# A change to a kernel

A Trainium2 kernel in Tile. Each change is traced through the code before it is run; then its result is given, and at the end why.

## The inputs

From the reference program:

~~~python
D_MODEL = 1024
BATCH = 1
SEQ = 2048
DEPTH = 2
CHUNK = 64
TM_HEAD = 64
TM_WIDTH = D_MODEL // 2
TM_HEADS = TM_WIDTH // TM_HEAD
TM_DECAY_RANK = 64
TM_AICL_RANK = 64
TM_LN_EPS = 64e-5
SC_WIDTH = D_MODEL // 2
SC_KERNEL = 3
CF_WIDTH = D_MODEL // 2
CF_KERNEL = 31
SSD_HEAD = 64
SSD_WIDTH = D_MODEL // 2
SSD_HEADS = SSD_WIDTH // SSD_HEAD
SSD_STATE = 128
SSD_GROUPS = 2
SSD_HPG = SSD_HEADS // SSD_GROUPS
SSD_CONV = 4
SSD_XBC = SSD_WIDTH + 2 * SSD_GROUPS * SSD_STATE
TM_COLS = 4 * TM_WIDTH + TM_DECAY_RANK + TM_AICL_RANK
SC_COLS = 4 * SC_WIDTH
EVEN_COLS = TM_COLS + SC_COLS
CF_COLS = 3 * CF_WIDTH
SSD_COLS = SSD_WIDTH + SSD_XBC + SSD_HEADS
ODD_COLS = CF_COLS + SSD_COLS
NORM_EPS = 1e-6
kernel_name = "hybrid_rwkv7_shortconv_conformer_ssd_trunk"
_first_inputs = setup_inputs
_narrow_inputs = setup_inputs
~~~

The reference program's inputs, by name, type and shape:

~~~text
x: float32 [1, 2048, 1024]
c: float32 [1, 1024]
ada_w: float32 [2, 1024, 3072]
ada_b: float32 [2, 3072]
norm_pre: float32 [2, 1024]
norm_post: float32 [2, 1024]
ev_w_in: float32 [1, 1024, 4224]
ev_w_out: float32 [1, 1024, 1024]
tm_mu: float32 [1, 2176]
tm_w0: float32 [1, 512]
tm_w2: float32 [1, 64, 512]
tm_a0: float32 [1, 512]
tm_a2: float32 [1, 64, 512]
tm_k_k: float32 [1, 8, 64]
tm_k_a: float32 [1, 8, 64]
tm_r_k: float32 [1, 8, 64]
tm_lnx_g: float32 [1, 512]
tm_lnx_b: float32 [1, 512]
sc_conv_w: float32 [1, 3, 512]
od_w_in: float32 [1, 1024, 3080]
od_w_out: float32 [1, 1024, 1024]
cf_conv_w: float32 [1, 31, 512]
cf_conv_b: float32 [1, 512]
cf_ln_g: float32 [1, 512]
cf_ln_b: float32 [1, 512]
ssd_conv_w: float32 [1, 4, 1024]
ssd_conv_b: float32 [1, 1024]
ssd_dt_bias: float32 [1, 8]
ssd_a_log: float32 [1, 8]
ssd_d: float32 [1, 8]
ssd_norm_g: float32 [1, 512]
~~~

## The kernel

This version passes the check below. Parts that the changes do not touch are left out, as marked.

~~~python
from contextlib import ExitStack
from copy import copy
import numpy as np
import concourse.bass as bass
import concourse.tile as tile
from concourse import mybir
from concourse._compat import with_exitstack
F32 = mybir.dt.float32
F32R = mybir.dt.float32r
BF16 = mybir.dt.bfloat16
AF = mybir.ActivationFunctionType
ALU = mybir.AluOpType
AX = mybir.AxisListType
PSUM = bass.MemoryType.PSUM
DRAM = bass.MemoryType.DRAM
P = 128
D = 1024
KT = D // P
HALF = 1024
BL = 512
CH = 64
TM_TILES = 17
DECAY = 0.5 * float(np.exp(-0.5))
_COLS = [
# ... lines 25 to 28 left out
_OFF = {}
# ... lines 30 to 33 left out
NCOL = _n
_CONST = [("ident", 128), ("maskbd", 128), ("onesbd", 128), ("tri", 128), ("parity", 2), ("xinit", 512)]
_COFF = {}
# ... lines 37 to 40 left out
NCONST = _n - 512
# ... lines 42 to 56 left out
class Job:
    def __init__(self, src, evac, pre=None, mm=None, split=None):
        self.src, self.evac, self.pre, self.mm, self.split = src, evac, pre, mm, split
class Clock:
    def __init__(self):
        self.now, self.chain = 0.0, 0.0
        self.t = dict.fromkeys("VAGD", 0.0)
# ... lines 64 to 82 left out
    def lag(self, eng):
        return self.t[eng] - self.now
class Metered:
    def __init__(self, engine, name, clock):
        self.engine, self.name, self.clock = engine, name, clock
    def __getattr__(self, op):
        f = getattr(self.engine, op)
        def call(*args, **kw):
            self.clock.spend(self.name, op, args, kw)
            return f(*args, **kw)
        return call
class Core:
    def __init__(self, nc, clock):
        self.vector, self.scalar, self.gpsimd = (Metered(e, n, clock) for e, n in ((nc.vector, "V"), (nc.scalar, "A"), (nc.gpsimd, "G")))
        self.tensor, self.sync = Metered(nc.tensor, "P", clock), Metered(nc.sync, "D", clock)
class Feed:
    def __init__(self, trunk, order):
        self.trunk, self.jobs = trunk, list(dict.fromkeys(job for job, _, _ in order))
        self.raw, self.w = [], {}
    def fetch(self):
        if self.jobs and len(self.raw) < 2:
            self.raw.append((self.jobs[0], self.trunk.raw(self.jobs.pop(0).src)))
    def prepare(self):
        if self.raw and len(self.w) < 2:
            job, r = self.raw.pop(0)
            self.w[job] = (job.split or self.trunk.split_w)(r)
class Trunk:
    def __init__(self, ctx, tc, I, out, T, dbg=None):
        self.clock, self.due, self.rings, self.inuse = Clock(), {}, {}, set()
        self.ctx, self.tc, self.nc, self.I, self.out, self.T = ctx, tc, Core(tc.nc, self.clock), I, out, T
        self.NH = T // HALF
        self.quick, self.ev, self.aux, self.bg, self.post, self.tail, self.urgent, self.slow = ([] for _ in range(8))
        self.held, self.act_free, self.waiting = False, 2, 0
        self.gated, self.lag, self.pace, self.slack = True, LAG, PACE[0], SLACK[0]
        self.h, self.wo = {}, {}
        nc = self.nc
        pool = lambda n, b, **k: ctx.enter_context(tc.tile_pool(name=n, bufs=b, **k))
        self.const = pool("const", 1)
        self.act = pool("act", 2)
        self.wp = pool("wp", 4)
        self.xp = pool("xp", 2)
        self.small = pool("small", 3)
        self.pp = pool("pp", 3, space=PSUM)
        self.tr = pool("tr", 2, space=PSUM)
        self.ch = pool("ch", 1, space=PSUM)
        self.yps = pool("yps", 2, space=PSUM)
        self.dram = pool("dram", 1, space=DRAM)
    def step(self, queue):
        held = False
        if queue:
            gen, c = queue[0], self.clock
            lag = self.lag[0 if queue is self.bg else 1 if queue is self.ev or queue is self.quick else 2 if queue is not self.slow else 3]
            if self.gated and (self.due.get(gen, 0) > c.now or c.lag("V") > lag or c.lag("A") > 2 * lag or c.lag("G") > 4 * lag):
                return self.held
            c.chain = 0.0
            try:
                held = next(gen)
                self.due[gen] = c.chain and c.chain + self.slack[queue is self.bg]
            except StopIteration:
                self.due.pop(gen, None)
                queue.pop(0)
            c.chain = 0.0
        return held
    def evacuate(self, job, bl, ps):
        rest = job.evac(bl, ps)
        if rest is not None:
            while next(rest, None) == "blocked":
                yield
            self.waiting -= 1
            yield
            yield from rest
        else:
            self.waiting -= 1
            yield
    def side(self):
        if self.urgent and not self.held:
            self.step(self.urgent)
        else:
            self.held = self.step(self.slow)
    def tick(self):
        for queue in (self.bg, self.quick, self.ev, self.aux, self.post, self.tail):
            self.step(queue)
        self.side()
    def wait(self):
        self.clock.now += 0.2
        self.tick()
    def drain(self, *queues):
        while any(queues):
            self.wait()
    def ready(self, made, key):
        while key not in made:
            self.wait()
        return made[key]
    def take(self, name, shape, bufs=1, busy=None):
        ring = self.rings.setdefault((id(self.t) if name != "tr" else 0, name), [])
        while len(ring) >= bufs and id(ring[-bufs]) in self.inuse:
            yield busy
        t = self.tr.tile(shape, F32, name=name) if name == "tr" else self.t.tile(shape, F32, name=name, bufs=bufs)
        ring.append(t)
        self.inuse.add(id(t))
        return t
    def now(self, steps):
        while True:
            try:
                next(steps)
            except StopIteration as e:
                return e.value
            self.wait()
    def pause(self, n):
        for _ in range(1 if self.gated else n):
            yield
    def free(self, t):
        self.inuse.remove(id(t))
    def col(self, name, a=0, b=None):
        lo, hi = _OFF[name]
        return self.cp[:, lo + a:(hi if b is None else lo + b)]
    def cst(self, name):
        lo, hi = _COFF[name]
        return self.cc[:, lo:hi]
    def setup(self):
        nc, I = self.nc, self.I
        self.cp = self.const.tile([P, NCOL], F32, name="cp")
        nc.sync.dma_start(out=self.cp, in_=I["cols"])
        self.cc = self.const.tile([P, NCONST], F32, name="cc")
        nc.scalar.dma_start(out=self.cc, in_=I["consts"][:, :NCONST])
        self.ident = self.cst("ident")
        d = self.const.tile([P, 80], F32, name="derived")
        self.derived = d
        n = [0]
        def take(w):
            n[0] += w
            return d[:, n[0] - w:n[0]]
        V = nc.vector
# ... lines 216 to 232 left out
        self.carry = self.const.tile([P, 17 + 8], F32, name="carry")
        V.memset(self.carry, 0.0)
        self.ones = self.const.tile([P, P], F32, name="ones")
        V.memset(self.ones, 1.0)
        self.nhalf = self.const.tile([P, 8], F32, name="nhalf")
        V.memset(self.nhalf, -0.5)
        self.gp = {}
        self.mod = [self.const.tile([P, 24], F32, name=f"mod{l}") for l in range(2)]
        self.gs = [self.const.tile([P, 16], F32, name=f"gs{l}") for l in range(2)]
        self.yready = [0, 0]
        NBLK = self.T // BL
        self.y = [[self.dram.tile([P, KT, BL], F32, name=f"y{l}_{b}") for b in range(NBLK)] for l in range(2)]
        self.x1 = [self.dram.tile([P, D], F32, name=f"x1_{t}") for t in range(self.T // P)]
    def mod_tile(self, l, j, r):
        nc = self.nc
        m = self.mod[l][:, j:j + 1]
        nc.vector.scalar_tensor_tensor(out=r, in0=r, scalar=0.5, in1=self.cact, op0=ALU.mult, op1=ALU.mult, accum_out=m)
        nc.vector.tensor_tensor(out=m, in0=m, in1=self.col("ada_b", 24 * l + j, 24 * l + j + 1), op=ALU.add)
        if 8 <= j < 16:
            nc.vector.scalar_tensor_tensor(out=self.gs[l][:, j - 8:j - 7], in0=m, scalar=1.0,
                                           in1=self.col("norm_pre", 8 * l + j - 8, 8 * l + j - 7), op0=ALU.add, op1=ALU.mult)
        if j >= 16:
            nc.vector.tensor_tensor(out=self.gs[l][:, j - 8:j - 7], in0=m, in1=self.col("norm_post", 8 * l + j - 16, 8 * l + j - 15),
                                    op=ALU.mult)
    def modulation(self, l, tiles, spread):
        for j in tiles:
            r = self.raw(self.I["ada_w"][l, j], "h")
            for _ in range(spread):
                yield True
            self.mod_tile(l, j, r)
            yield
    def gate_row(self, l):
        nc = self.nc
        V = nc.vector
        gs = self.gs[l]
        dg = self.xp.tile([P, 8, P], F32, name="h")
        V.tensor_tensor(out=dg, in0=self.ident.unsqueeze(1).broadcast_to([P, 8, P]),
                        in1=gs[:, 8:16].unsqueeze(2).broadcast_to([P, 8, P]), op=ALU.mult)
        gp = self.const.tile([P, D], F32, name="gp")
        for hb in range(2):
            ps = yield from self.take("tr", [P, BL], 2)
            for q in range(4):
                nc.tensor.matmul(ps[:, q * P:(q + 1) * P], lhsT=self.ones, rhs=dg[:, hb * 4 + q], start=True, stop=True)
            V.tensor_copy(gp[:, hb * BL:(hb + 1) * BL], ps)
            self.free(ps)
            yield True
        self.gp[l] = gp
    def raw(self, src, tag="x", pool=None, bufs=2):
        r = (pool or self.xp).tile([P, D], F32, name=tag, bufs=bufs)
        self.nc.sync.dma_start(out=r if len(src.shape) == 2 else r.rearrange("p (k t) -> p k t", k=src.shape[1]), in_=src)
        return r
    def split(self, hi, lo, raw, eng=None):
        self.nc.scalar.copy(out=hi, in_=raw)
        (eng or self.nc.gpsimd).tensor_tensor(out=lo, in0=raw, in1=hi.bitcast(F32), op=ALU.subtract)
    def split_w(self, r, pool=None, bufs=4):
        w = []
        for z in range(2):
            t = (pool or self.wp).tile([P, 2, BL], F32R, name="w", bufs=bufs)
            self.split(t[:, 0], t[:, 1], r[:, z * BL:(z + 1) * BL])
            w.append(t)
        return lambda i, k: w[k // 4][:, i, (k % 4) * P:(k % 4 + 1) * P]
    def proj_part(self, ps, w, a, k):
        for i, j in ((0, 0), (0, 1), (1, 0)):
            self.nc.tensor.matmul(ps, lhsT=w(i, k), rhs=a[:, j, k * BL:(k + 1) * BL],
                                  start=(k == 0 and i + j == 0), stop=(k == KT - 1 and i == 1))
            yield
    def proj(self, ps, w, a):
        n = 0
        for k in range(KT):
            for _ in self.proj_part(ps, w, a, k):
                n += 1
                if n % self.pace == 0:
                    self.tick()
    def run_jobs(self, order, l, hooks, feed=None, begun=()):
        feed = feed or Feed(self, order[len(begun):])
        more = lambda n, i: any(o[i] == order[n][i] for o in order[n + 1:])
        if not feed.w:
            feed.fetch()
            feed.fetch()
            feed.prepare()
        for n, (job, bl, b) in enumerate(order):
            hooks.get(n, lambda: None)()
            if n < len(begun):
                if job.pre:
                    job.pre(bl)
                self.waiting += 1
                self.ev.append(self.evacuate(job, bl, begun[n]))
                continue
            if job not in feed.w:
                feed.prepare()
            a = self.ready(self.h, (l, b))
            if job.pre:
                job.pre(bl)
            while self.waiting > 2:
                self.wait()
            ps = self.pp.tile([P, BL], F32, name="pp")
            feed.prepare()
            feed.fetch()
            (job.mm or self.proj)(ps, feed.w[job], a)
            if not more(n, 0):
                del feed.w[job]
            if not more(n, 2):
                self.act_free += 1
            self.waiting += 1
            self.ev.append(self.evacuate(job, bl, ps))
            if len(self.ev) == 1:
                self.step(self.ev)
    def norm_rows(self, x):
        nc = self.nc
        ss = self.small.tile([P, 1], F32, name="ss")
        ss2 = self.small.tile([P, 2], F32, name="ss2")
        sq = yield from self.take("tA", [P, BL], busy=True)
        for z in range(2):
            nc.scalar.activation(out=sq, in_=x[:, z * BL:(z + 1) * BL], func=AF.Square, accum_out=ss2[:, z:z + 1])
        self.free(sq)
        nc.vector.tensor_tensor(out=ss, in0=ss2[:, 0:1], in1=ss2[:, 1:2], op=ALU.add)
        self.rstd(ss, D, 1e-6)
        nc.scalar.mul(out=x, in_=x, mul=ss)
    def to_columns(self, l, a, xs, d0, nd, off, eng=None):
        nc = self.nc
        n = len(xs) * P
        ps = yield from self.take("tr", [P, BL], 2, True)
        for dd in range(nd):
            for q, x in enumerate(xs):
                nc.tensor.transpose(out=ps[:, dd * n + q * P:dd * n + (q + 1) * P], in_=x[:, (d0 + dd) * P:(d0 + dd + 1) * P],
                                    identity=self.ident)
        for dd in range(nd):
            d = d0 + dd
            tmp = yield from self.take("yo", [P, n], 2, True)
            nc.scalar.activation(out=tmp, in_=ps[:, dd * n:(dd + 1) * n], func=AF.Identity,
                                 scale=self.gs[l][:, d:d + 1], bias=self.mod[l][:, d:d + 1])
            o = slice(d * BL + off, d * BL + off + n)
            nc.scalar.copy(out=a[:, 0, o], in_=tmp)
            (eng or nc.vector).tensor_tensor(out=a[:, 1, o], in0=tmp, in1=a.bitcast(F32)[:, 0, o], op=ALU.subtract)
            self.free(tmp)
        self.free(ps)
    def x_rows(self, l, t, x):
        self.nc.sync.dma_start(out=x, in_=self.I["x"][t * P:(t + 1) * P] if l == 0 else self.x1[t])
        return x
    def hblock(self, l, b, spread=1, late=None):
        a = None
        for half in range(2):
            if half and late:
                xs = ahead
            else:
                xs = [self.x_rows(l, b * 4 + half * 2 + q, self.xp.tile([P, D], F32, name="h")) for q in range(2)]
            if late and not half and l == 0:
                ahead = [self.x_rows(l, b * 4 + 2 + q, late()) for q in range(2)]
            for _ in range(spread):
                yield True
            for x in xs:
                yield from self.norm_rows(x)
            if late and not half and l:
                ahead = [self.x_rows(l, b * 4 + 2 + q, late()) for q in range(2)]
            for _ in range(spread):
                yield True
            if a is None:
                while not self.act_free:
                    yield True
                a = self.act_tile()
            for g in range(4):
                yield from self.to_columns(l, a, xs, 2 * g, 2, half * 256)
                for _ in range(spread):
                    yield True
        self.h[l, b] = a
    def act_tile(self):
        self.act_free -= 1
        return self.act.tile([P, 2, KT * BL], F32R, name="act")
    def first_block(self, srcs):
        nc, t = self.nc, self.t
        c = t.tile([1, D], F32, name="c")
        nc.sync.dma_start(out=c, in_=self.I["c"])
        xs = [self.x_rows(0, q, t.tile([P, D], F32, name="x0", bufs=4)) for q in range(4)]
        load = lambda src, name, bufs: self.raw(src, name, t, bufs)
        r, raws, ws = {}, [], []
        for d in range(KT):
            for j in (8 + d, d):
                r[j] = load(self.I["ada_w"][0, j], "ada", 9)
            if d < len(srcs):
                raws.append(load(srcs[d], "raw", len(srcs)))
        crow = []
        for z in range(2):
            ps = self.pp.tile([P, BL], F32, name="pp")
            nc.tensor.matmul(ps, lhsT=self.ones[0:1], rhs=c[:, z * BL:(z + 1) * BL], start=True, stop=True)
            crow.append(ps)
        self.cact = self.const.tile([P, D], F32, name="gp")
        for z in range(2):
            o = self.cact[:, z * BL:(z + 1) * BL]
            nc.scalar.activation(out=o, in_=crow[z], func=AF.Tanh, scale=0.5)
            nc.vector.scalar_tensor_tensor(out=o, in0=o, scalar=1.0, in1=crow[z], op0=ALU.add, op1=ALU.mult)
        for x in xs:
            yield from self.norm_rows(x)
        a = self.act_tile()
        pss, done = [self.pp.tile([P, BL], F32, name="pp") for _ in srcs], [0] * len(srcs)
        def products(end):
            for n, w in enumerate(ws):
                for k in range(done[n], end):
                    list(self.proj_part(pss[n], w, a, k))
                done[n] = end
        for d in range(KT):
            for j in (8 + d, d):
                self.mod_tile(0, j, r[j])
            yield from self.to_columns(0, a, xs, d, 1, 0, nc.vector if d == KT - 1 else nc.gpsimd)
            products(d)
            if raws:
                ws.append(self.split_w(raws.pop(0), t, 2 * len(srcs)))
        products(KT)
        self.h[0, 0] = a
        self.begun = pss
    def rstd(self, ss, n, eps):
        nc = self.nc
        nc.gpsimd.tensor_scalar(out=ss, in0=ss, scalar1=1.0 / n, scalar2=eps, op0=ALU.mult, op1=ALU.add)
        nc.gpsimd.tensor_tensor(out=ss, in0=ss, in1=self.nhalf[:, 0:1], op=ALU.pow)
    def w_out(self, l, dh, spread=0):
        w = None
        for k in range(0, KT, 2):
            s = slice(k * BL, (k + 2) * BL)
            r = self.raw(self.I["w_out"][l, dh][:, s], "h")
            for _ in range(spread):
                yield True
            if w is None:
                while not self.act_free:
                    yield True
                w = self.act_tile()
            self.split(w[:, 0, s], w[:, 1, s], r, self.nc.vector)
            self.wo[l, dh] = w
            for kk in (k, k + 1):
                self.wo[l, dh, kk] = w
            yield
    def out_proj(self, l, order, hooks):
        nc = self.nc
        V = nc.vector
        gp = self.ready(self.gp, l)
        tiles = list(range(self.T // P))
        y, raws, pss, uses, ticks = {}, {}, {}, [0, 0], 0
        def fetch():
            if tiles and not raws:
                t = tiles.pop(0)
                while self.yready[l] <= t:
                    self.wait()
                b, o = t // 4, (t % 4) * P
                raws[t] = self.raw(self.y[l][b][:, :, o:o + P])
        def prepare():
            for t in list(raws):
                y[t] = self.split_w(raws.pop(t))
        for n, (t, dh) in enumerate(order):
            hooks.get(n, lambda: None)()
            if t not in y:
                fetch()
                prepare()
                fetch()
            while self.waiting > max(2 - n, 0):
                self.wait()
            ps = self.pp.tile([P, BL], F32, name="pp")
# ... lines 487 to 500 left out
            if dh == 0:
                ss2 = self.small.tile([P, 2], F32, name="ss2")
# ... lines 503 to 511 left out
            x = self.x_rows(l, t, self.xp.tile([P, D], F32, name="x"))
            ss = self.small.tile([P, 1], F32, name="ss")
# ... lines 514 to 522 left out
    def even_setup(self):
        nc = self.nc
        p = self.st
        self.SC = p.tile([P, 16, 2, P], F32, name="SC")
        self.AR = p.tile([P, 16, P], F32, name="AR")
        self.BKT = p.tile([P, 16, 2, CH], F32, name="BKT")
        self.UV = p.tile([P, 16, 2, CH], F32, name="UV")
        self.scal = p.tile([P, 16, 2], F32, name="scal")
        self.PL = p.tile([P, 16], F32, name="PL")
        self.reset = p.tile([P, BL], BF16, name="reset")
# ... lines 533 to 535 left out
        self.lora = [p.tile([P, 2, BL], F32R, name=f"lora{bl}") for bl in range(2)]
        self.S = [None] * 4
        for g in range(4):
            s = p.tile([P, CH], F32, name=f"S{g}", bufs=2)
            nc.vector.memset(s, 0.0)
            self.S[g] = s
    def mixed(self, ps, ti, tag):
        nc = self.nc
        q = self.t.tile([P, BL + 1], F32, name="q")
        nc.scalar.activation(out=q[:, 1:BL + 1], in_=ps, func=AF.Copy, scale=self.col("mu", ti, ti + 1))
        nc.gpsimd.tensor_copy(q[:, 0:1], self.carry[:, ti:ti + 1])
        nc.gpsimd.tensor_copy(self.carry[:, ti:ti + 1], q[:, BL:BL + 1])
        o = yield from self.take(tag, [P, BL], 2, "blocked")
        nc.vector.scalar_tensor_tensor(out=o, in0=ps, scalar=self.omu[:, ti:ti + 1], in1=q[:, 0:BL], op0=ALU.mult, op1=ALU.add)
        return o
    def even(self, h):
        A = self.nc.scalar
        W = lambda ti: self.I["w_in0"][ti]
        V = self.nc.vector
        lo, hi = slice(0, 64), slice(64, 128)
        def evac_wda(bl, ps):
            while self.decays[bl]:
                yield "blocked"
            self.decays[bl] = 4
            o = yield from self.mixed(ps, 16, "tG")
            A.activation(out=o[lo], in_=o[lo], func=AF.Tanh)
            yield
            w, a = self.lora[bl][:, 0], self.lora[bl][:, 1]
            A.copy(out=w[lo], in_=o[lo])
            A.copy(out=a[hi], in_=o[hi])
            V.tensor_tensor(out=w[hi], in0=o[lo], in1=w.bitcast(F32)[lo], op=ALU.subtract)
            V.tensor_tensor(out=a[lo], in0=o[hi], in1=a.bitcast(F32)[hi], op=ALU.subtract)
            self.free(o)
            written.append(bl)
            yield
        written = []
        jobs = [Job(W(16), evac_wda)]
        for g in range(4):
            jobs += self.rwkv_jobs(h, g, W, written)
            jobs += self.shortconv_jobs(h, g, W)
        N = len(jobs)
        pair = lambda n: [(n, 0), (n + 1, 0), (n, 1), (n + 1, 1)]
        if h:
            first, order = 2, pair(0)
        else:
            first = FIRST
            again = [copy(job) for job in jobs[:first]]
            jobs += again
            order = [(n, 0) for n in range(first)] + [(N + n, 1) for n in range(first)]
        for n in range(first, N):
            order += pair(n) if n in (9, 17, 25, N - 2) else [] if n in (10, 18, 26, N - 1) else [(n, 0), (n, 1)]
        return [(jobs[n], bl, 2 * h + bl) for n, bl in order]
    def rwkv_jobs(self, h, p, W, written):
        nc = self.nc
        V, A, G, TE = nc.vector, nc.scalar, nc.gpsimd, nc.tensor
        t = self.t
        mult, add = ALU.mult, ALU.add
        R = (slice(0, 64), slice(64, 128))
# ... lines 594 to 599 left out
        def pre(bl):
            self.aux.append(decay(bl))
        def decay(bl):
            if bl == 0:
                raw = t.tile([P, P], F32, name="w2a2")
                nc.sync.dma_start(out=raw, in_=self.I["w2a2"][:, p * P:(p + 1) * P])
                yield
                w2[:] = [t.tile([P, P], F32R, name=n) for n in ("wh", "ah", "wal")]
                for r in range(2):
                    for half in R:
                        A.copy(out=w2[r][half], in_=raw[R[r]])
                    V.tensor_tensor(out=w2[2][R[r]], in0=raw[R[r]], in1=w2[r].bitcast(F32)[R[r]], op=ALU.subtract)
                yield
# ... lines 613 to 623 left out
            pt = t.tile([P, 8, CH + 1], F32, name="tP", bufs=2)
            G.memset(pt[:, :, 0:1], 1.0)
            A.activation(out=pt[:, :, 1:CH + 1], in_=c3(lw), func=AF.Exp)
            pi = t.tile([P, BL], F32, name="tPI")
# ... lines 628 to 633 left out
            th = t.tile([P, BL], F32, name="tD", bufs=2)
# ... lines 635 to 638 left out
            e = t.tile([P, BL], F32, name="tE")
# ... lines 640 to 643 left out
        def evac_k(bl, ps):
# ... lines 645 to 654 left out
            bk = BK[bl] = t.tile([P, 8, P], F32, name="BK", bufs=2)
# ... lines 656 to 661 left out
        def norm(bl, sq):
# ... lines 663 to 668 left out
            ss = self.small.tile([P, 4, 2], F32, name="kss")
# ... lines 670 to 674 left out
        def evac_r(bl, ps):
            rm = yield from self.mixed(ps, p, "tG")
            yield
            self.post.append(scores(bl, rm))
            yield
# ... lines 680 to 727 left out
        def evac_v(bl, ps):
            vm = yield from self.mixed(ps, 8 + p, "tG")
            self.post.append(value(bl, vm))
            yield
        def value(bl, vm):
# ... lines 733 to 735 left out
            o = bv[bl] = t.tile([P, BL], F32, name="bv", bufs=2)
# ... lines 737 to 749 left out
        def evac_g(bl, ps):
            gm = yield from self.mixed(ps, 12 + p, "tG")
            th = yield from self.take("tA", [P, BL], 1, "blocked")
            A.activation(out=th, in_=gm, func=AF.Tanh, scale=0.5)
            yield
            o = sg[bl] = t.tile([P, BL], F32, name="sg", bufs=2)
            V.scalar_tensor_tensor(out=o, in0=th, scalar=1.0, in1=gm, op0=add, op1=mult)
            self.free(gm)
            self.free(th)
            yield
        return [Job(W(4 + p), evac_k, pre), Job(W(p), evac_r), Job(W(8 + p), evac_v), Job(W(12 + p), evac_g)]
    def wkv(self, h, p, bv, sg, valued, turned):
        while len(valued) < 2 or len(turned) < 2:
            yield
        for bl in range(2):
            yp = [self.yps.tile([P, 4, CH], F32, name="yp") for r in range(2)]
# ... lines 766 to 771 left out
            y = self.t.tile([P, 8, CH], F32, name="X")
# ... lines 773 to 776 left out
    def inverse(self):
        nc = self.nc
        V, A, TE = nc.vector, nc.scalar, nc.tensor
        t, SC = self.t, self.SC
        while self.y_live:
            yield
        X = t.tile([P, 16, 32], F32, name="X")
        nc.sync.dma_start(out=X.rearrange("p j t -> p (j t)"), in_=self.I["consts"][:, NCONST:NCONST + 512])
        mult, add = ALU.mult, ALU.add
        TT = t.tile([P, 32, 32], F32, name="BK", bufs=2)
        quad = [(1 - q // 2, q % 2, slice(q * 32, q * 32 + 32)) for q in range(4)]
        for hd, blk, rows in quad:
# ... lines 789 to 792 left out
        for i in range(1, 32):
            J = i // 2 + 1
            pr = t.tile([P, J, i + 1], F32, name="pr")
# ... lines 796 to 799 left out
        X0 = t.tile([P, 16, 2, 16], F32, name="tE")
# ... lines 801 to 803 left out
        V1 = t.tile([P, 16, 32], F32, name="pr")
        ps = yield from self.take("tr", [P, 16, 32], 2)
        XF = t.tile([P, 32, 16, 2], F32, name="BK", bufs=2)
        V.tensor_tensor(out=XF, in0=X.rearrange("p j t -> p t j").unsqueeze(3).broadcast_to([P, 32, 16, 2]),
                        in1=self.cst("parity").unsqueeze(1).unsqueeze(1).broadcast_to([P, 32, 16, 2]), op=mult)
        XT = t.tile([P, 32, 2, 16], F32, name="BK", bufs=2)
# ... lines 810 to 818 left out
        for hd, blk, rows in quad:
# ... lines 820 to 822 left out
        ps = yield from self.take("tr", [P, 16, 32], 2)
# ... lines 824 to 830 left out
    def wkv_chunk(self, p, c, yp):
        nc = self.nc
        V, A, G, TE = nc.vector, nc.scalar, nc.gpsimd, nc.tensor
        SC, AR, UV, BKT = self.SC, self.AR, self.UV, self.BKT
        R = (slice(0, 64), slice(64, 128))
        S = self.S[p]
        PL = self.PL[:, c:c + 1]
        sp = self.small.tile([P, CH], F32, name="sp", bufs=2)
        G.tensor_scalar(out=sp, in0=S, scalar1=PL, scalar2=None, op0=ALU.mult)
        zp = self.ch.tile([P, CH], F32, name="ch")
# ... lines 841 to 843 left out
        z = self.small.tile([P, CH], F32, name="z", bufs=2)
        V.tensor_copy(z, zp)
        yield
        up = self.ch.tile([P, CH], F32, name="ch")
# ... lines 848 to 853 left out
        sps = self.ch.tile([P, CH], F32, name="ch")
        for r in range(2):
            TE.matmul(sps[R[r]], lhsT=BKT[:, c, r], rhs=UV[:, c, r], start=True, stop=True)
        sn = self.st.tile([P, CH], F32, name=f"S{p}", bufs=2)
        V.scalar_tensor_tensor(out=sn, in0=sps, scalar=PL, in1=sp, op0=ALU.mult, op1=ALU.add)
        rows = R[c % 2]
# ... lines 860 to 865 left out
    def wkv_out(self, h, p, bl, y, bv, sg):
        nc = self.nc
        V, A, G, TE = nc.vector, nc.scalar, nc.gpsimd, nc.tensor
        add, mult = ALU.add, ALU.mult
        m = self.small.tile([P, 8], F32, name="ym")
# ... lines 871 to 878 left out
        v = self.small.tile([P, 8], F32, name="yv")
# ... lines 880 to 886 left out
        ps = yield from self.take("tr", [P, BL], 2)
# ... lines 888 to 903 left out
    def shortconv_jobs(self, h, g, W):
        nc = self.nc
        V, A, G = nc.vector, nc.scalar, nc.gpsimd
        add, mult = ALU.add, ALU.mult
        t = self.t
        hs, us = [None, None], [None, None]
        w = self.col("sc_w")
        cr = self.carry[:, 17 + 2 * g:19 + 2 * g]
        def evac_h(bl, ps):
            hs[bl] = yield from self.take("tG", [P, BL], 2, "blocked")
            A.copy(out=hs[bl], in_=ps)
        def evac_c(bl, ps):
            u = t.tile([P, BL + 2], F32, name="q")
            V.tensor_tensor(out=u[:, 2:BL + 2], in0=ps, in1=hs[bl], op=mult)
            self.free(hs[bl])
            G.tensor_copy(u[:, 0:2], cr)
            G.tensor_copy(cr, u[:, BL:BL + 2])
            acc = us[bl] = yield from self.take("sc", [P, BL], 2, "blocked")
            A.mul(out=acc, in_=u[:, 0:BL], mul=w[:, g:g + 1])
            for j in (1, 2):
                yield
                V.scalar_tensor_tensor(out=acc, in0=u[:, j:j + BL], scalar=w[:, 4 * j + g:4 * j + g + 1], in1=acc, op0=mult, op1=add)
        def evac_b(bl, ps):
            V.tensor_tensor(out=us[bl], in0=ps, in1=us[bl], op=mult)
        def evac_g(bl, ps):
            th = yield from self.take("tA", [P, BL], 1, "blocked")
            A.activation(out=th, in_=ps, func=AF.Tanh, scale=0.5)
            V.scalar_tensor_tensor(out=th, in0=th, scalar=1.0, in1=ps, op0=add, op1=mult)
            yield
            V.scalar_tensor_tensor(out=us[bl], in0=us[bl], scalar=0.5, in1=th, op0=mult, op1=mult)
            self.free(th)
            nc.sync.dma_start(out=self.y[0][h * 2 + bl][:, 4 + g, :], in_=us[bl])
            self.free(us[bl])
            yield
        return [Job(W(25 + g), evac_h), Job(W(21 + g), evac_c), Job(W(17 + g), evac_b), Job(W(29 + g), evac_g)]
    def odd_setup(self):
        nc = self.nc
        V = nc.vector
        p = self.st
        mult = ALU.mult
        self.cfw = p.tile([P, 124], F32, name="cfw")
        V.tensor_scalar(out=self.cfw, in0=self.col("cf_w"), scalar1=0.5, scalar2=None, op0=mult)
        self.sdw = p.tile([P, 40], F32, name="sdw")
        V.tensor_scalar(out=self.sdw, in0=self.cp[:, _OFF["sd_w"][0]:_OFF["sd_b"][1]], scalar1=0.5, scalar2=None, op0=mult)
        self.na = p.tile([P, 8], F32, name="na")
        nc.scalar.activation(out=self.na, in_=self.col("a_log"), func=AF.Exp)
        V.tensor_scalar(out=self.na, in0=self.na, scalar1=-1.0, scalar2=None, op0=mult)
        self.ccf = p.tile([P, 4, 30], F32, name="ccf")
        V.memset(self.ccf, 0.0)
        self.csd = p.tile([P, 8, 3], F32, name="csd")
        V.memset(self.csd, 0.0)
        s = p.tile([P, BL], F32, name="S", bufs=2)
        V.memset(s, 0.0)
        self.S = s
    def odd(self, b):
        W = lambda ti: self.I["w_in1"][ti]
        st = {"B": [None] * 2, "C": [None] * 2, "sz": [None] * 4, "co": [None] * 4, "cg": [None] * 4}
        jobs = [Job(W(24), lambda bl, ps: self.evac_dt(b, st, ps), mm=self.mm_dt, split=self.split_dt)]
        for j in range(4):
            jobs.append(Job(W(16 + j), lambda bl, ps, j=j: self.evac_xbc(j, st, ps)))
        for j in range(4):
            jobs.append(Job(W(20 + j), lambda bl, ps, j=j: self.evac_xbc(4 + j, st, ps)))
        def last(bl, ps, f=jobs[-1].evac):
            for q in range(4):
                self.bg.append(self.ssd_chunk(b, q, st))
            return f(bl, ps)
        jobs[-1].evac = last
        for j in range(4):
            jobs.append(Job(W(12 + j), lambda bl, ps, j=j: self.evac_gate(st["sz"], j, ps, "sz")))
        cf = []
        for j in range(4):
            cf.append(Job(W(4 + j), lambda bl, ps, j=j: self.evac_glu(st, j, ps)))
            cf.append(Job(W(j), lambda bl, ps, j=j: self.evac_val(st, j, ps)))
            cf.append(Job(W(8 + j), lambda bl, ps, j=j: self.evac_gate(st["cg"], j, ps, "cg")))
        def last(bl, ps, f=cf[-1].evac):
            yield from f(bl, ps)
            self.post.append(self.conf_out(b, st))
        cf[-1].evac = last
        return [(job, 0, b) for job in jobs + cf]
    def evac_gate(self, out, j, ps, tag):
        out[j] = th = yield from self.take(tag, [P, BL], 4, "blocked")
        self.nc.scalar.activation(out=th, in_=ps, func=AF.Tanh, scale=0.5)
        self.nc.vector.scalar_tensor_tensor(out=th, in0=th, scalar=1.0, in1=ps, op0=ALU.add, op1=ALU.mult)
    def evac_glu(self, st, g, ps):
        st["th"] = yield from self.take("tA", [P, BL], 1, "blocked")
        self.nc.scalar.activation(out=st["th"], in_=ps, func=AF.Tanh, scale=0.5)
    def evac_val(self, st, g, ps):
        nc = self.nc
        V, G = nc.vector, nc.gpsimd
        u = yield from self.take("u", [P, BL + 30], 2, "blocked")
        G.tensor_copy(u[:, 0:30], self.ccf[:, g])
        V.scalar_tensor_tensor(out=u[:, 30:BL + 30], in0=st["th"], scalar=1.0, in1=ps, op0=ALU.add, op1=ALU.mult)
        self.free(st["th"])
        G.tensor_copy(self.ccf[:, g], u[:, BL:BL + 30])
        self.post.append(self.conv31(st, g, u))
    def conv31(self, st, g, u):
        nc = self.nc
        V, A, G = nc.vector, nc.scalar, nc.gpsimd
        add, mult = ALU.add, ALU.mult
        w = lambda j: self.cfw[:, 4 * j + g:4 * j + g + 1]
        acc = st["co"][g] = self.t.tile([P, BL], F32, name="co", bufs=4)
        side = self.t.tile([P, BL], F32, name="cs")
# ... lines 1006 to 1009 left out
        for n, j in enumerate(dve):
            V.scalar_tensor_tensor(out=acc, in0=u[:, j:j + BL], scalar=w(j), in1=acc, op0=mult, op1=add)
            if pool and n % 3 == 0:
                j = pool.pop(0)
                pr = self.t.tile([P, BL], F32, name="pr", bufs=2)
# ... lines 1015 to 1021 left out
    def conf_out(self, b, st):
        nc = self.nc
        V, A, G, TE = nc.vector, nc.scalar, nc.gpsimd, nc.tensor
# ... lines 1025 to 1028 left out
        for q in range(4):
# ... lines 1030 to 1033 left out
            sts = self.small.tile([P, 6], F32, name="bst")
            V.bn_stats(out=sts, in_=ps)
            mv = self.small.tile([P, 2], F32, name="bmv")
# ... lines 1037 to 1040 left out
            x = t.tile([P, BL], F32, name="xn", bufs=4)
# ... lines 1042 to 1045 left out
        for g in range(4):
# ... lines 1047 to 1050 left out
            w = t.tile([P, BL], F32, name="cs")
            A.activation(out=w, in_=ps, func=AF.Identity, scale=self.col("cf_g", g, g + 1), bias=self.col("cf_lb", g, g + 1))
            th = t.tile([P, BL], F32, name="pr", bufs=2)
# ... lines 1054 to 1062 left out
    def evac_xbc(self, j, st, ps):
        nc = self.nc
        V, A, G = nc.vector, nc.scalar, nc.gpsimd
        add, mult = ALU.add, ALU.mult
        t = self.t
        u = t.tile([P, BL + 3], F32, name="u4", bufs=2)
        A.copy(out=u[:, 3:BL + 3], in_=ps)
        G.tensor_copy(u[:, 0:3], self.csd[:, j])
        G.tensor_copy(self.csd[:, j], u[:, BL:BL + 3])
        acc = t.tile([P, BL], F32, name="sx" if j < 4 else "sB" if j < 6 else "sC", bufs=2)
# ... lines 1073 to 1077 left out
        th = t.tile([P, BL], F32, name="th", bufs=2)
# ... lines 1079 to 1088 left out
    def xs_t(self, st, j, x):
        yield from self.pause(5)
        ps = yield from self.take("tr", [P, 4, P], 2)
        for q in range(4):
            self.nc.tensor.transpose(out=ps[:, q], in_=x[:, q * P:(q + 1) * P], identity=self.ident)
        if "xT" not in st:
            st["xT"] = self.t.tile([P, 4, BL], F32, name="xT")
        self.nc.scalar.copy(out=st["xT"][:, :, j * P:(j + 1) * P], in_=ps)
        self.free(ps)
        st["xT_done"] = j == 3
        yield
    def split_dt(self, r):
        nc = self.nc
        w = self.wp.tile([P, 2, BL], F32R, name="w")
        r3 = r.rearrange("p (k c) -> p k c", k=KT)
        w3 = w.rearrange("p i (k c) -> p (i k) c", k=KT // 2, c=P)
        nc.scalar.copy(out=w3, in_=r3)
        nc.vector.tensor_tensor(out=w3[:, :, 8:16], in0=r3[:, :, 8:16], in1=w3.bitcast(F32)[:, :, 8:16], op=ALU.subtract)
        return w3
    def mm_dt(self, ps, w3, a):
        for k in range(KT):
            for j in range(2):
                self.nc.tensor.matmul(ps, lhsT=w3[:, k], rhs=a[:, j, k * BL:(k + 1) * BL],
                                      start=(k == 0 and j == 0), stop=(k == KT - 1 and j == 1))
            self.tick()
    def evac_dt(self, b, st, ps):
        raw = yield from self.take("tA", [16, BL], 1, "blocked")
        self.nc.scalar.copy(out=raw, in_=ps[0:16])
        self.aux.append(self.ssd_dt(b, st, raw))
    def ssd_dt(self, b, st, raw):
        nc = self.nc
        V, A, G, TE = nc.vector, nc.scalar, nc.gpsimd, nc.tensor
# ... lines 1121 to 1123 left out
        ps = yield from self.take("tr", [P, 4, 16], 2)
# ... lines 1125 to 1128 left out
        r = t.tile([P, 4, 16], F32, name="dtr")
        V.tensor_copy(r, ps)
        self.free(ps)
        mk = lambda n, bufs=1: t.tile([P, 4, 8], F32, name=n, bufs=bufs)
# ... lines 1133 to 1151 left out
        ps = yield from self.take("tr", [P, 4, 8], 2)
        TE.matmul(ps, lhsT=self.cst("tri"), rhs=da, start=True, stop=True)
# ... lines 1154 to 1157 left out
        ps = yield from self.take("tr", [32, P], 2)
        TE.transpose(out=ps, in_=acs.rearrange("p c h -> p (c h)"), identity=self.ident)
        at = t.tile([32, P], F32, name="at")
        V.tensor_copy(at, ps)
        self.free(ps)
        ad = self.dram.tile([32, P], F32, name=f"acs{b}")
# ... lines 1164 to 1168 left out
    def ssd_chunk(self, b, q, st):
        nc = self.nc
        V, A, G, TE = nc.vector, nc.scalar, nc.gpsimd, nc.tensor
# ... lines 1172 to 1180 left out
        rep = t.tile([P, 8, P], F32, name="rep", bufs=2)
        nc.sync.dma_start(out=rep, in_=ad[q * 8:(q + 1) * 8].unsqueeze(0).broadcast_to([P, 8, P]))
        ps = yield from self.take("tr", [P, 4, P], 2)
# ... lines 1184 to 1187 left out
        cb = t.tile([P, 2, P], F32, name="cb")
        V.tensor_tensor(out=cb, in0=ps[:, 0:2], in1=self.cst("tri").unsqueeze(1).broadcast_to([P, 2, P]), op=mult)
        BT = t.tile([P, 2, P], F32, name="BT")
        A.copy(out=BT, in_=ps[:, 2:4])
        self.free(ps)
        cd = self.small.tile([P, 8], F32, name="cd")
        A.activation(out=cd, in_=rep[:, :, P - 1], func=AF.Exp)
        de = self.small.tile([P, 8], F32, name="de")
        V.tensor_tensor(out=de, in0=rep[:, :, P - 1], in1=acs[:, q], op=sub)
        A.activation(out=de, in_=de, func=AF.Exp)
        xd = t.tile([P, BL], F32, name="xd")
        V.tensor_tensor(out=h3(xd), in0=x, in1=hb(dt[:, q]), op=mult)
        yield
        xw = t.tile([P, BL], F32, name="xw")
# ... lines 1202 to 1211 left out
        sps = self.ch.tile([P, BL], F32, name="ch")
        for g in range(2):
            TE.matmul(sps[:, g * 256:(g + 1) * 256], lhsT=BT[:, g], rhs=xw[:, g * 256:(g + 1) * 256], start=True, stop=True)
        yo = self.yps.tile([P, BL], F32, name="yp")
        for g in range(2):
            TE.matmul(yo[:, g * 256:(g + 1) * 256], lhsT=C[g][:, ts], rhs=self.S[:, g * 256:(g + 1) * 256], start=True, stop=True)
        yd = self.yps.tile([P, BL], F32, name="yp")
# ... lines 1219 to 1221 left out
        sn = self.st.tile([P, BL], F32, name="S", bufs=2)
# ... lines 1223 to 1225 left out
        y = t.tile([P, BL], F32, name="sy")
# ... lines 1227 to 1233 left out
        ps = yield from self.take("tr", [P, BL], 2)
# ... lines 1235 to 1242 left out
        sq = t.tile([P, BL], F32, name="th", bufs=2)
        ss = self.small.tile([P, 1], F32, name="ss")
# ... lines 1245 to 1249 left out
        ps = yield from self.take("tr", [P, 4, P], 2)
# ... lines 1251 to 1255 left out
        self.free(ps)
        nc.sync.dma_start(out=self.y[1][b][:, 4:8, ts], in_=o)
        self.free(o)
        yield
LAG = 3.0, 2.0, 2.0, 2.0
PACE = 2, 4
SLACK = (0.2, 0.4),
EARLY = 7
FIRST = 5
SSDW = 512
POOL_TAPS = 5
def tile_trunk(ctx, tc, I, out, T):
    k = Trunk(ctx, tc, I, out, T)
    k.setup()
    NH = T // HALF
    NB = T // BL
    with ExitStack() as e:
        k.t = e.enter_context(tc.tile_pool(name="start", bufs=1))
        list(k.first_block([I["w_in0"][ti] for ti in (16, 4, 0)]))
    with ExitStack() as e:
        k.st = e.enter_context(tc.tile_pool(name="st0", bufs=1))
        k.t = e.enter_context(tc.tile_pool(name="t0", bufs=1))
        k.even_setup()
        k.slow += [k.modulation(0, range(16, 24), 1), k.modulation(1, range(24), 1), k.gate_row(0)]
        order = [o for h in range(NH) for o in k.even(h)]
        L, n = len(order) // NH, T // P
        rows = k.SC[:, 8:].rearrange("p c r n -> p (c r n)")
        held = [rows[:, q * D:(q + 1) * D] for q in range(2)]
        hooks = {0: lambda: (k.urgent.append(k.hblock(0, 1, late=held.pop)), k.side())}
        for h in range(NH):
            hooks[(h + 1) * L - EARLY] = lambda b=2 * h + 2: k.urgent.extend(
                k.hblock(0, b + i) if b < NB else k.w_out(0, i) for i in range(2))
        k.run_jobs(order, 0, hooks, begun=k.begun)
        k.drain(k.slow)
        order = [(t, dh) for t in range(n - 2) for dh in range(2)] + [(t, dh) for dh in range(2) for t in (n - 2, n - 1)]
        order1 = [o for b in range(NB) for o in k.odd(b)]
        feed = Feed(k, order1)
        spare = lambda: k.t.tile([P, D], F32, name="BK", bufs=2)
        k.out_proj(0, order, {2 * n - EARLY: lambda: k.urgent.append(k.hblock(1, 0, late=spare)),
                              2 * n - 1: lambda: (feed.fetch(), feed.prepare())})
        k.drain(k.ev, k.quick, k.aux, k.urgent, k.bg, k.post, k.tail)
    with ExitStack() as e:
        k.st = e.enter_context(tc.tile_pool(name="st1", bufs=1))
        k.t = e.enter_context(tc.tile_pool(name="t1", bufs=1))
        k.odd_setup()
        k.gated, k.pace = False, PACE[1]
        L = len(order1) // NB
        hooks = {b * L: lambda b=b: k.slow.append(k.hblock(1, b + 1, 8) if b + 1 < NB else k.w_out(1, 0, 8)) for b in range(NB)}
        hooks[NB * L - 1] = lambda: k.urgent.append(k.w_out(1, 1))
        k.slow.append(k.gate_row(1))
        k.run_jobs(order1, 1, hooks, feed)
        k.out_proj(1, [(t, dh) for t in range(n) for dh in range(2)], {})
        k.drain(k.ev, k.quick, k.aux, k.bg, k.post, k.tail)
    return k
def lay_out(inputs):
# ... lines 1311 to 1313 left out
    tiles = lambda w: np.ascontiguousarray(w.reshape(KT, P, w.shape[1] // P, P).transpose(2, 1, 0, 3)).reshape(-1, P, D)
    f["ada_w"] = np.ascontiguousarray(a["ada_w"].transpose(0, 2, 1)).reshape(2, 24, P, D)
    f["c"] = a["c"]
    f["w_in0"] = tiles(a["ev_w_in"][0])
# ... lines 1318 to 1337 left out
def kernel(**inputs):
    import concourse.bacc as bacc
    from concourse.bass_utils import run_bass_kernel_spmd
    T = inputs["x"].shape[1]
    nc = bacc.Bacc("TRN2", target_bir_lowering=False, num_devices=1)
    arrays, I = {}, {}
    for n, v in lay_out(inputs).items():
        arrays[f"in_{n}_dram"] = v
        I[n] = nc.dram_tensor(f"in_{n}_dram", v.shape, mybir.dt.from_np(v.dtype), kind="ExternalInput").ap()
    out = nc.dram_tensor("out_0_dram", (T, D), F32, kind="ExternalOutput").ap()
# ... lines 1348 to 1352 left out
~~~

## The check

Each version is built for the chip and then run in the instruction-level simulator with its race detector on. The run must end, and the outputs must be finite and agree with the reference within bounds. A version can fail by a data race, a semaphore race, a deadlock, NaN or inf, wrong values, a read of memory that it has not written, or a refusal by the build. The simulator fills memory that was never written with NaN and refuses most reads of bytes that still belong to an earlier tile. Tile gives a tile its slot at its first write; tiles of one tag take their slots in the order in which the code first writes them, while other ready work may be reordered; a deadlock over slots is found when the kernel is built.

## Change 1, to the kernel above

~~~diff
--- before.py
+++ after.py
@@ -1,5 +1,4 @@
 from contextlib import ExitStack
-from copy import copy
 import numpy as np
 import concourse.bass as bass
 import concourse.tile as tile
@@ -143,16 +142,16 @@
                 queue.pop(0)
             c.chain = 0.0
         return held
-    def evacuate(self, job, bl, ps):
+    def evacuate(self, job, bl, ps, counts=True):
         rest = job.evac(bl, ps)
         if rest is not None:
             while next(rest, None) == "blocked":
                 yield
-            self.waiting -= 1
+            self.waiting -= counts
             yield
             yield from rest
         else:
-            self.waiting -= 1
+            self.waiting -= counts
             yield
     def side(self):
         if self.urgent and not self.held:
@@ -315,8 +314,10 @@
             if n < len(begun):
                 if job.pre:
                     job.pre(bl)
-                self.waiting += 1
-                self.ev.append(self.evacuate(job, bl, begun[n]))
+                self.waiting += n < 3
+                self.ev.append(self.evacuate(job, bl, begun[n], n < 3))
+                if not more(n, 2):
+                    self.act_free += 1
                 continue
             if job not in feed.w:
                 feed.prepare()
@@ -398,47 +399,62 @@
     def act_tile(self):
         self.act_free -= 1
         return self.act.tile([P, 2, KT * BL], F32R, name="act")
-    def first_block(self, srcs):
+    def first_blocks(self, srcs):
         nc, t = self.nc, self.t
-        c = t.tile([1, D], F32, name="c")
-        nc.sync.dma_start(out=c, in_=self.I["c"])
-        xs = [self.x_rows(0, q, t.tile([P, D], F32, name="x0", bufs=4)) for q in range(4)]
-        load = lambda src, name, bufs: self.raw(src, name, t, bufs)
+        c = self.xp.tile([P, D], F32, name="h")
+        nc.sync.dma_start(out=c[0:1], in_=self.I["c"])
+        load_x = lambda q: self.x_rows(0, q, t.tile([P, D], F32, name="x0", bufs=8))
+        xs = [load_x(q) for q in range(4)]
         r, raws, ws = {}, [], []
         for d in range(KT):
             for j in (8 + d, d):
-                r[j] = load(self.I["ada_w"][0, j], "ada", 9)
-            if d < len(srcs):
-                raws.append(load(srcs[d], "raw", len(srcs)))
+                r[j] = self.raw(self.I["ada_w"][0, j], "ada", t, ADA)
+            for n in range(len(srcs)):
+                if d == WSTEP[n]:
+                    raws.append((d, self.raw(srcs[n])))
+            for q in range(4):
+                if d == XSTEP[q]:
+                    xs.append(load_x(4 + q))
         crow = []
         for z in range(2):
             ps = self.pp.tile([P, BL], F32, name="pp")
-            nc.tensor.matmul(ps, lhsT=self.ones[0:1], rhs=c[:, z * BL:(z + 1) * BL], start=True, stop=True)
+            nc.tensor.matmul(ps, lhsT=self.ones[0:1], rhs=c[0:1, z * BL:(z + 1) * BL], start=True, stop=True)
             crow.append(ps)
         self.cact = self.const.tile([P, D], F32, name="gp")
         for z in range(2):
             o = self.cact[:, z * BL:(z + 1) * BL]
             nc.scalar.activation(out=o, in_=crow[z], func=AF.Tanh, scale=0.5)
             nc.vector.scalar_tensor_tensor(out=o, in0=o, scalar=1.0, in1=crow[z], op0=ALU.add, op1=ALU.mult)
-        for x in xs:
+        for x in xs[:4]:
             yield from self.norm_rows(x)
-        a = self.act_tile()
-        pss, done = [self.pp.tile([P, BL], F32, name="pp") for _ in srcs], [0] * len(srcs)
-        def products(end):
+        a = [self.act_tile() for _ in range(2)]
+        tiles = [self.pp.tile([P, BL], F32, name="pp") for _ in range(3)] + [self.ch.tile([P, BL], F32, name="ch")]
+        tiles += [self.yps.tile([P, BL], F32, name="yp") for _ in range(2)]
+        self.begun = dict(zip(BEGUN, tiles))
+        done = dict.fromkeys(BEGUN, 0)
+        def products(b, end):
             for n, w in enumerate(ws):
-                for k in range(done[n], end):
-                    list(self.proj_part(pss[n], w, a, k))
-                done[n] = end
+                for k in range(done[n, b], end):
+                    list(self.proj_part(self.begun[n, b], w, a[b], k))
+                done[n, b] = max(end, done[n, b])
+        d1 = 0
         for d in range(KT):
             for j in (8 + d, d):
                 self.mod_tile(0, j, r[j])
-            yield from self.to_columns(0, a, xs, d, 1, 0, nc.vector if d == KT - 1 else nc.gpsimd)
-            products(d)
-            if raws:
-                ws.append(self.split_w(raws.pop(0), t, 2 * len(srcs)))
-        products(KT)
-        self.h[0, 0] = a
-        self.begun = pss
+            yield from self.to_columns(0, a[0], xs[:4], d, 1, 0)
+            products(0, d)
+            while raws and raws[0][0] <= d:
+                ws.append(self.split_w(raws.pop(0)[1], t, 2 * len(srcs)))
+            for q in range(4):
+                if d == XSTEP[q] + 1:
+                    yield from self.norm_rows(xs[4 + q])
+            for _ in range(COLS1[d]):
+                yield from self.to_columns(0, a[1], xs[4:], d1, 1, 0, nc.gpsimd if d1 % 2 else None)
+                products(1, d1)
+                d1 += 1
+        for b in range(2):
+            products(b, KT)
+            self.h[0, b] = a[b]
     def rstd(self, ss, n, eps):
         nc = self.nc
         nc.gpsimd.tensor_scalar(out=ss, in0=ss, scalar1=1.0 / n, scalar2=eps, op0=ALU.mult, op1=ALU.add)
@@ -575,13 +591,7 @@
             jobs += self.shortconv_jobs(h, g, W)
         N = len(jobs)
         pair = lambda n: [(n, 0), (n + 1, 0), (n, 1), (n + 1, 1)]
-        if h:
-            first, order = 2, pair(0)
-        else:
-            first = FIRST
-            again = [copy(job) for job in jobs[:first]]
-            jobs += again
-            order = [(n, 0) for n in range(first)] + [(N + n, 1) for n in range(first)]
+        first, order = (2, pair(0)) if h else (3, BEGUN)
         for n in range(first, N):
             order += pair(n) if n in (9, 17, 25, N - 2) else [] if n in (10, 18, 26, N - 1) else [(n, 0), (n, 1)]
         return [(jobs[n], bl, 2 * h + bl) for n, bl in order]
@@ -1261,7 +1271,8 @@
 PACE = 2, 4
 SLACK = (0.2, 0.4),
 EARLY = 7
-FIRST = 5
+BEGUN = [(0, 0), (1, 0), (0, 1), (1, 1), (2, 0), (2, 1)]
+ADA, WSTEP, XSTEP, COLS1 = 8, (0, 1, 2), (1, 2, 3, 4), (0, 0, 0, 0, 0, 2, 3, 3)
 SSDW = 512
 POOL_TAPS = 5
 def tile_trunk(ctx, tc, I, out, T):
@@ -1271,7 +1282,7 @@
     NB = T // BL
     with ExitStack() as e:
         k.t = e.enter_context(tc.tile_pool(name="start", bufs=1))
-        list(k.first_block([I["w_in0"][ti] for ti in (16, 4, 0)]))
+        list(k.first_blocks([I["w_in0"][ti] for ti in (16, 4, 0)]))
     with ExitStack() as e:
         k.st = e.enter_context(tc.tile_pool(name="st0", bufs=1))
         k.t = e.enter_context(tc.tile_pool(name="t0", bufs=1))
@@ -1279,13 +1290,11 @@
         k.slow += [k.modulation(0, range(16, 24), 1), k.modulation(1, range(24), 1), k.gate_row(0)]
         order = [o for h in range(NH) for o in k.even(h)]
         L, n = len(order) // NH, T // P
-        rows = k.SC[:, 8:].rearrange("p c r n -> p (c r n)")
-        held = [rows[:, q * D:(q + 1) * D] for q in range(2)]
-        hooks = {0: lambda: (k.urgent.append(k.hblock(0, 1, late=held.pop)), k.side())}
+        hooks = {}
         for h in range(NH):
             hooks[(h + 1) * L - EARLY] = lambda b=2 * h + 2: k.urgent.extend(
                 k.hblock(0, b + i) if b < NB else k.w_out(0, i) for i in range(2))
-        k.run_jobs(order, 0, hooks, begun=k.begun)
+        k.run_jobs(order, 0, hooks, begun=list(k.begun.values()))
         k.drain(k.slow)
         order = [(t, dh) for t in range(n - 2) for dh in range(2)] + [(t, dh) for dh in range(2) for t in (n - 2, n - 1)]
         order1 = [o for b in range(NB) for o in k.odd(b)]
~~~

### Trace

1. The diff, hunk by hunk.
   - The `copy` import is dropped.
   - `evacuate` gains `counts`, and `waiting` falls by `counts`.
   - `run_jobs` counts only begun entries with `n < 3`, and may raise `act_free`.
   - `first_block` becomes `first_blocks`. It builds two `act` tiles, loads eight `x0` rows, puts `c` in `xp` tag `h` and weights in `xp` tag `x`, sets `ada` to 8 slots, and spreads six product groups over `pp` x3, `ch` and `yp` x2.
   - `even` uses `BEGUN` for h = 0.
   - Constants `BEGUN`, `ADA`, `WSTEP`, `XSTEP` and `COLS1` replace `FIRST`.
   - The hook at 0 that ran `hblock(0, 1)` through `SC[:, 8:]` is removed.
   - `begun` is passed as a list of dict values.

2. PSUM banks. The pools hold pp 3 + tr 2 + ch 1 + yps 2 = 8 banks, and `[P, BL]` in fp32 is 2048 bytes, one bank. `crow` takes pp slots 0 and 1; the three begun pp tiles take 2, 0, 1. The last two wait for the Tanh and the `scalar_tensor_tensor` that read `crow`, and neither depends on a product. Each of the six groups owns a bank, so one group's start flag cannot clear another's written-bits; the Trainium skill's PSUM page gives that clear the scope of one bank times the quadrants written. `start` is set only at k = 0, i = j = 0, so interleaving the groups is sound.

3. Do the products read columns not yet written? At d = 0, `ws` is empty when `products(0, 0)` runs; w0 is appended afterwards. At d = 1, w0 takes k = 0. At d = 3 all three weights are present, and w2 catches up with k = 0..2. For block 1, `COLS1` gives d1 = 0,1 at d = 5, 2..4 at d = 6 and 5..7 at d = 7, which sums to 8. `products(1, d1)` stops before d1, and the closing `products(b, KT)` finishes both blocks. All keys (n, b) exist in `done`. The scale and bias of column d1 come from `mod_tile` at loop step d1, never later than the current d. Every read has its writer ahead of it.

4. The rows of block 1. Loads occur at d = 1..4, giving eight entries in eight `x0` slots. `norm_rows` runs on xs[4..7] at d = 2..5, and at d = 5 that line stands before the `COLS1` loop, so xs[7] is normalised in time. `n = len(xs) * P` is 512 with nd = 1, one full `tr` bank.

5. Could the loads deadlock? Three weight sources share two `x` slots. On the sync queue src2 waits for `split_w(src0)`, issued at d = 0. That step, and the ScalarE work ahead of it, needs c, x0..3, ada 8, ada 0 and src0, all loaded earlier. The ninth `ada` load (d = 4) waits for `mod_tile` at d = 0; the d = 7 pair waits for d = 3. The x4 row needed at d = 2 precedes src2, and x5 follows it but is needed only at d = 3. Every wait points at an earlier loop step, so there is no cycle. The six `w` tiles fit their 6 slots and are never recycled inside the pool.

6. The `c` tile. Only partition 0 is written by `out=c[0:1]`, and the matmul reads `c[0:1, ...]` with `self.ones[0:1]`. No unwritten partition is read. The start pool gains 16 KiB for x0 and loses 12 for raw, 4 for c and 4 for one ada slot, so it shrinks.

7. Slots counted by `waiting`. Dict order gives n = 0..2 the pp tiles (0,0), (1,0), (0,1); n = 3 is ch, n = 4 and 5 are yp. After the six, `waiting` is 3. Job n = 6 waits until wda0 has been evacuated, then reuses that slot; n = 7 waits for k0, n = 8 for wda1. The FIFO `ev` then passes k1, r0, r1 with `counts` False. The count tracks the three pp slots exactly.

8. Are ch and yp overtaken by new tiles? `wkv` waits for `len(valued) < 2 or len(turned) < 2` to clear. `evac_v` entries stand behind r1 in `ev`, so `valued` cannot complete before k1 and r1 are read. `wkv_chunk` allocates `ch` only later. `norm`, `scores` and `value` are partly unseen; `inverse`'s printed PSUM takes are all `tr`. No conflict appears in the printed lines.

9. The order of h = 0. The new sequence equals h = 1's: `pair(0)`, then (2,0), (2,1). It has 6 + 60 = 66 entries for N = 33, and h = 1 also has 66, so L = 66. The sources 16, 4, 0 are jobs 0, 1, 2. `Feed` starts after six entries, so it never wants the begun jobs. As h = 1 already runs this order without copies, the copied jobs are unnecessary.

10. The activation slots. Two `act_tile` calls bring `act_free` from 2 to 0. Blocks 0 and 1 end at positions 63 and 65, each adding one, while `hblock(0, 2)` queued at 59 waits on `act_free`. The new increment in the begun branch never fires, since later entries use both blocks. `self.h[0, 1]` is set before `ready` asks for it.

11. Does removing the SC staging expose unwritten bytes? The staging filled only chunks 8..15, whereas chunks 0..7 had no such filling and go through the same code, so nothing printed relies on it. `k.side()` merely gave urgent work a first step; `slow` advances through `tick`, and `drain(k.slow)` still completes it.

12. Is `BEGUN` damaged? `order = BEGUN` followed by `order += ...` extends the module list in place. Within one build `first_blocks` has read it before `even(0)`, and `even(0)` is called once, so the first build has the right 66 entries. A second `tile_trunk` in one process would start from 66 and grow to 126, duplicating jobs. The printed check describes one build followed by a run, so this remains a conditional hazard.

13. Weighing. The riskiest new access is a product group held in `ch` or `yp` until evacuation; the `valued`/`turned` gate in `wkv` together with FIFO `ev` closes it. Weight loads, column order, slot counts and space also close. The remaining doubts are the list mutation under repeated builds and the unseen lines. The forecast is a pass.

Verdict before the run: it passes the check (chance of passing: 79 in 100).

### Result

The version passed the check.

## Why change 1 passed

A near version deadlocked:

~~~text
DeadlockException: Deadlock detected!
Tile h_5528 (needed by I-5529, InstDMACopy from kernel.py::91) is waiting for a slot of tag 'h' (without tag= or offset=, a tile's tag is its name) of pool 'xp' (bufs=2); all of that tag's slots are held by h_4782, h_4784.
Tile w2a2_8920 (needed by I-8921, InstDMACopy from kernel.py::91) is waiting for a slot of tag 'w2a2' (without tag= or offset=, a tile's tag is its name) of pool 't0' (bufs=1); all of that tag's slots are held by w2a2_7545.
[cut]
~~~

From that version to this one:

~~~diff
--- before.py
+++ after.py
@@ -144,5 +144,4 @@
         return held
     def evacuate(self, job, bl, ps, counts=True):
-        self.waiting += counts
         rest = job.evac(bl, ps)
         if rest is not None:
@@ -316,4 +315,5 @@
                 if job.pre:
                     job.pre(bl)
+                self.waiting += n < 3
                 self.ev.append(self.evacuate(job, bl, begun[n], n < 3))
                 if not more(n, 2):
@@ -335,4 +335,5 @@
             if not more(n, 2):
                 self.act_free += 1
+            self.waiting += 1
             self.ev.append(self.evacuate(job, bl, ps))
             if len(self.ev) == 1:
~~~

`first_blocks` leaves six finished product groups in PSUM, but only n = 0, 1 and 2 hold the three `pp` slots. `self.waiting += n < 3` runs before each begun generator is queued, so `waiting` is 3 when job 6 meets `while self.waiting > 2`. Job 6 must let the first evacuation be emitted before its matmuls reuse that slot. For later jobs, `self.waiting += 1` stands beside `self.ev.append(...)`. The two `yps` tiles and the `ch` tile are left out of the count by `n < 3`.

The near version counted inside `evacuate`. That is a generator, so nothing runs until its first `next`, and `step` advances only `queue[0]`. Queued evacuations were therefore uncounted: `waiting` stayed at most 1 and the guard never held. Matmuls for new `pp` tiles were written ahead of the evacuations that free the slots.

The message names `h` waiting behind h_4782 and h_4784, and `w2a2` behind w2a2_7545. It is cut and the printed part names no `pp` tile. Likely these are downstream: their readers or releases stand behind PE work that waits for a `pp` slot. The deciding rule comes from the code: generator bodies are lazy, so the count must rise when the tile is queued.

The deadlock is reported at build, so no program reaches a chip.

The trace in hindsight. The forecast was right. Step 7 decided it: `waiting` is 3 after the six begun entries, so jobs 6, 7 and 8 are held for wda0, k0 and wda1. Recounted: 1 + 4 × 8 = 33 jobs, 6 + 60 = 66 entries, `COLS1` sums to 8, and 8 PSUM banks are used.

Step 7 did not say why the increment must stand outside the generator, which is what the near run shows. Step 8 rested partly on left-out lines of `norm`, `scores` and `value`; the pass settles that doubt for the simulator. Step 11's doubt about unfilled `SC` bytes is settled likewise. Step 12's growth of `BEGUN` under a second build was not run; the passing version has it.

To carry over. When a change queues Python generators whose tiles hold PSUM slots and a counter limits new tiles, check that the counter rises at the append rather than in the generator body, and that it counts only tiles of the guarded pool.
